# A change to a kernel

A Trainium2 kernel in raw Bass. Each change is traced through the code before it is run; then its result is given, and at the end why.

## The inputs

From the reference program:

~~~python
D_MODEL = 1024
BATCH = 1
SEQ = 512
DEPTH = 2
DEC_BATCH = 8
DEC_SEQ = 8
PAST_LEN = 512
PAGE_SIZE = 128
N_MIXERS = 2
N_NSA_LAYERS = (DEPTH + 1) // 2
N_GDN_LAYERS = DEPTH // 2
NSA_HEAD_DIM = 64
NSA_HEADS = D_MODEL // NSA_HEAD_DIM
NSA_KV_GROUPS = 4
NSA_Q_WIDTH = NSA_HEADS * NSA_HEAD_DIM
NSA_KV_WIDTH = NSA_KV_GROUPS * NSA_HEAD_DIM
NSA_N_KV = 6
NSA_CACHED = 4
NSA_IN = NSA_Q_WIDTH + NSA_N_KV * NSA_KV_WIDTH + 3 * NSA_HEADS
CMP_BLOCK = 32
CMP_STRIDE = 16
SEL_BLOCK = 64
SEL_TOP_N = 8
WINDOW = 512
NSA_Q_BLOCK = 64
FORCE_BONUS = 1e4
REL_BUCKETS = 32
REL_MAX_DIST = 128
GDN_HEAD_K = 128
GDN_HEAD_V = 128
GDN_QK_HEADS = D_MODEL // GDN_HEAD_K
GDN_V_HEADS = 2 * GDN_QK_HEADS
GDN_QK_W = GDN_QK_HEADS * GDN_HEAD_K
GDN_V_W = GDN_V_HEADS * GDN_HEAD_V
GDN_CONV = 4
GDN_CONV_CH = 2 * GDN_QK_W + GDN_V_W
GDN_IN = GDN_CONV_CH + GDN_V_W + 2 * GDN_V_HEADS
GDN_CHUNK = 64
FFN_HIDDEN = 4 * D_MODEL
RMS_EPS = 1e-6
NEG_INF = -1e30
~~~

The reference program's inputs, by name, type and shape:

~~~text
x_prompt: float32 [1, 512, 1024]
x_sample: float32 [8, 8, 1024]
cache_kv: float32 [1, 40, 128, 4, 4, 64]
cache_win: float32 [1, 8, 512, 2, 4, 64]
state_ssm: float32 [1, 8, 16, 128, 128]
state_conv: float32 [1, 8, 3, 4096]
page_table: int32 [8, 4]
rel_bias: float32 [32, 16]
norm_mix: float32 [2, 1024]
norm_ffn: float32 [2, 1024]
norm_final: float32 [1024]
nsa_w_in: float32 [1, 1024, 2608]
nsa_w_out: float32 [1, 1024, 1024]
nsa_cmp_w1: float32 [1, 2, 32, 64, 64]
nsa_cmp_w2: float32 [1, 2, 64, 64]
nsa_cmp_pe: float32 [1, 2, 32, 64]
gdn_w_in: float32 [1, 1024, 6176]
gdn_conv_w: float32 [1, 4, 4096]
gdn_a_log: float32 [1, 16]
gdn_dt_bias: float32 [1, 16]
gdn_norm_w: float32 [1, 128]
gdn_w_out: float32 [1, 2048, 1024]
ffn_w1: float32 [2, 1024, 4096]
ffn_w2: float32 [2, 4096, 1024]
~~~

## The kernel

This version passes the check below. Parts that the changes do not touch are left out, as marked.

~~~python
from contextlib import ExitStack
import numpy as np
import concourse.bass as bass
from concourse import mybir
F32 = mybir.dt.float32
I32 = mybir.dt.int32
ALU = mybir.AluOpType
ACT = mybir.ActivationFunctionType
AX = mybir.AxisListType.X
D = 1024
KD = D // 128
TP = 512
NSEQ, TD = 8, 8
TS = NSEQ * TD
T = TP + TS
PT = TP // 128
H, G, DH = 16, 4, 64
# ... lines 18 to 20 left out
CB, CST = 32, 16
# ... lines 22 to 27 left out
GH, GV = 8, 16
# ... lines 29 to 34 left out
def constants():
# ... lines 36 to 41 left out
    same = (i // 8 == j // 8)
    c["odd_of"], c["even_of"] = (i == (j | 1)), (i == j - j % 2)
# ... lines 44 to 51 stand in the diff
    out["lower_c"], out["upper_c"] = (i >= j).astype(np.float32), (i <= j).astype(np.float32)
    out["ident_c"] = (i == j).astype(np.float32)
# ... lines 54 to 87 left out
def release_semaphores(S, keep=()):
# ... lines 89 to 91 left out
    S.nc.all_engine_barrier(sem_only=True)
    S.held = kept
def keep_busy(S, times, bank, at=0):
    n = (512 - at) // 32
    for _ in range(times):
# ... lines 97 to 114 left out
        self.S, self.kslots = S, kslots
# ... lines 116 to 121 left out
def dense_prefetch(sp, S, nxt, prev=None):
# ... lines 123 to 144 left out
        per = 2 * d.body_groups()
# ... lines 146 to 152 left out
def dense_products(pe, S, d, moving, between=None):
# ... lines 154 to 156 left out
    def group(it, g):
        for ks in range(d.kslots):
# ... lines 159 to 161 left out
            if isinstance(it, int):
                pe.wait_ge(d.loaded[slot], 16 * (it * uses + v // SLOTS + 1))
            else:
                pe.wait_ge(d.loaded[slot], it * (16 * uses) + 16 * (v // SLOTS + 1))
            for m in range(2):
                pair = 2 * (g % 2) + m
                if ks == 0:
                    pe.wait_ge(d.bank_free, it * (2 * gb) + 2 * g + m + 1)
                for k in range(KD):
                    w = S.ring[:, slot, k * 256 + m * 128:k * 256 + m * 128 + 128]
                    x = moving(ks * KD + k)
                    first, last = ks == 0 and k == 0, ks == d.kslots - 1 and k == KD - 1
# ... lines 174 to 180 left out
        for it in range(iters):
# ... lines 182 to 204 left out
def dense_chunks(eng, S, d, emit, after=None, ready=None):
# ... lines 206 to 212 left out
    def body(it, groups):
        for g in range(groups):
            for m in range(2):
                eng.wait_ge(made, it * (2 * gb) + 2 * g + m + 1 + base)
# ... lines 217 to 236 left out
def norm_scalar(act, S, n, arrived=None):
# ... lines 238 to 250 left out
def norm_vector(dve, S, n, between=None):
# ... lines 252 to 271 left out
        S.pages_in = S.sem("pages_in")
# ... lines 273 to 297 left out
    rows = S.rows_dram[0:1, :]
# ... lines 299 to 303 left out
    near, rows = S.near_dram[0:1, :], S.rows_dram[0:1, :]
# ... lines 305 to 352 left out
    high = KD // 2
# ... lines 354 to 375 left out
def nsa_in_stage(S):
    nc = S.nc
    NS = NSEQ + 1
    STR = PAST // CST
    PP = NPG * NS
    HALF = CB // 4
    d = S.dense["nsa_in"]
    sem = S.sem
# ... lines 384 to 397 left out
        w2 = sb("cmp_w2", [128, 2, 128])
# ... lines 399 to 428 left out
        w1 = S.ring[:, 2:4].rearrange("p s (o i c) -> p s o i c", o=2, i=HALF)
# ... lines 430 to 432 left out
        columns = lambda u: NS * STR + (8 if u in (0, 2) else 0)
# ... lines 434 to 842 left out
        sem = S.sem
# ... lines 844 to 847 left out
        turned, turned_out, pv = sem("pa_turned"), sem("pa_turned_out"), sem("pa_pv")
        cmp_read, cstep, cexp, cready = sem("pa_cmp_read"), sem("pa_cstep"), sem("pa_cexp"), sem("pa_cready")
        cpv, o_done, o_out = sem("pa_cpv"), sem("pa_o_done"), sem("pa_o_out")
        S.keys_in, S.rows_in, S.blocks_in = ([sem(f"da_{k}_in{b}") for b in range(KV_BUFFERS)] for k in ("keys", "rows", "blocks"))
        vec, win_set, q_set, newb_set, news_set = sem("da_vec"), sem("da_win_set"), sem("da_q_set"), sem("da_newb_set"), sem("da_news_set")
# ... lines 853 to 872 left out
        slot, at = {}, 0
        for job in range(NJ):
# ... lines 875 to 881 left out
        chunk_no, at = {}, 0
# ... lines 883 to 896 left out
        def blocks_of(g):
            return [(0, i) for i in range(PT)] if g == 0 else (
                [(1, i) for i in range(1, PT)] if g == 1 else [(2, 2), (2, 3), (3, 3)])
# ... lines 900 to 1491 left out
        self.kind, self.part, self.index, self.units = kind, part, index, units
class Ended:
    def __init__(self, product, c11, c22, c21, c12, u3_set, blocks=4):
        self.product, self.blocks = product, blocks
# ... lines 1496 to 1507 left out
    blocks, u = [], 0
    for part in range(2):
# ... lines 1510 to 1520 left out
        sums = x_sum[:].rearrange("p a b t -> p (a b t)").rearrange("p (k t) -> p k t", t=T)
        self.sq = [sums[:, k] for k in range(6)] + [prod[:, 0, k] for k in range(2)]
        self.diag = prod[:, 1].rearrange("p a t -> p (a t)")[:, 0:640].rearrange("p (c t) -> p c t", c=5)
        self.columns = lambda kind: S.rstd[:, 1, 5 * kind:5 * kind + 5]
        flat = S.ps[:].rearrange("p b c -> p (b c)")
        self.sum = lambda c: flat[:, 384 * c:384 * c + 1]
        self.sums = flat[:, 0:1920].rearrange("p (c t) -> p c t", c=5)[:, :, 0]
        self.rows = S.pairs[:, 1]
        sem = lambda name: S.sem(f"final_{name}")
# ... lines 1530 to 1550 left out
    a_ = S.nc.scalar
# ... lines 1552 to 1577 left out
        mm = total(c)
# ... lines 1579 to 1623 left out
    sem = lambda name: S.sem(f"mlp{layer}_{name}")
    blocks = mlp_blocks()
# ... lines 1626 to 1898 left out
def add_seven_stage(S, name, pairs, q, nxt, room=None, back=None, block=None):
    nc = S.nc
    d = S.dense[name]
    sem = lambda k: S.sem(f"{name}_{k}")
    per = pairs // 4
    blocks = [range(per * i, per * i + per) for i in range(4)]
# ... lines 1905 to 1909 left out
        sums = [first_sums[:, 0], first_sums[:, 1], last_sum[:]]
# ... lines 1911 to 2052 left out
def gdn_in_stage(S):
# ... lines 2054 to 2056 left out
    sem = lambda name: S.sem(f"gi_{name}")
    NB = 16
    NT = PT + 1
# ... lines 2060 to 2065 left out
    with ExitStack() as ctx:
# ... lines 2067 to 2078 left out
        w0, w1 = sb("w0", [128, NT, GV]), sb("w1", [128, NT, GV])
# ... lines 2080 to 2095 left out
        gate_mm, gate_row, turned, gate, lut, cumsum_mm, zeroed = (
            sem(k) for k in ("gate_mm", "gate_row", "turned", "gate", "lut", "cumsum_mm", "zeroed"))
# ... lines 2098 to 2271 left out
        def _(act):
# ... lines 2273 to 2277 left out
            def first_tap(n, m):
# ... lines 2279 to 2285 left out
                a_.activation(cv[:, m, 0:CV], pre[:, 2 * (n % 2) + m, 0:CV], ACT.Copy,
                              scale=convw[:, 4 * h:4 * h + 1]).then_inc(tap0, 1)
# ... lines 2288 to 2313 left out
            for n in range(NB + 4):
                base = 4 * (n % 2)
                if n == 1:
                    act.wait_ge(mean_mm, 1)
                    for half in range(2):
                        a_.activation(root_tile[:, half * HT:half * HT + HT], S.ps[:, base + 1 + 2 * half, 0:HT], ACT.Sqrt,
                                      scale=1.0 / D, bias=S.eps[:]).then_inc(root, 1)
# ... lines 2321 to 2350 left out
                if n == 3:
                    act.wait_ge(gate, 5)
                    a_.activation(w1[:], w1[:], ACT.Exp).then_inc(lut, 1)
                    a_.activation(params[:, 0, :], params[:, 0, :], ACT.Exp).then_inc(lut, 1)
                if n == 4:
                    act.wait_ge(gate, 6)
                    a_.activation(w1[:], w1[:], ACT.Ln).then_inc(lut, 1)
# ... lines 2358 to 2365 left out
                if n < NB:
# ... lines 2367 to 2369 left out
                    a_.activation(prod[:, 0, 0:HT], S.ps[:, base, 0:HT], ACT.Copy).then_inc(c11, 1)
# ... lines 2371 to 2377 left out
        def _(pool):
# ... lines 2379 to 2391 left out
            def normalise(n):
                at = 2 * (n % 2)
# ... lines 2394 to 2416 left out
            def keep_last(n):
# ... lines 2418 to 2420 left out
                if n == NB - 1:
                    pool.wait_ge(last_normal, 2)
                    g.tensor_copy(S.conv_tail[:, :, 0:3], p[:, :, TP:TP + 3]).then_inc(last_set, 1)
                    g.tensor_copy(S.conv_tail[:, :, 3:].rearrange("p c (n t) -> p c n t", t=3),
                                  p[:, :, 3 + TP:].rearrange("p c (n t) -> p c n t", t=TD + 3)[:, :, :, TD:]).then_inc(last_set, 1)
                    return
                g.tensor_copy(last3[:, h:h + 2, :], p[:, :, TP:TP + 3]).then_inc(last_set, 1)
                g.tensor_copy(hist[:, h:h + 2, :].rearrange("p c (n t) -> p c n t", t=3),
                              p[:, :, 3 + TP:].rearrange("p c (n t) -> p c n t", t=TD + 3)[:, :, :, TD:]).then_inc(last_set, 1)
# ... lines 2430 to 2442 left out
        def _(dve):
# ... lines 2444 to 2498 left out
            for n in range(NB + 4):
# ... lines 2500 to 2511 left out
                if n == TURN + 1:
                    dve.wait_ge(turned, 1)
# ... lines 2514 to 2569 left out
                    v.tensor_tensor(prod[:, 0, HT:T], u2[:], c, ALU.add).then_inc(c12, 1)
            dve.wait_ge(unit, 16 - LATE)
# ... lines 2572 to 2578 stand in the diff
SHARED = 3 * 4 * HT
def late_root(S, e):
    return {12: S.state[:], 13: S.rstd[:, 0], 14: S.root2[:], 15: S.shared[:, 0:T]}[e]
# ... lines 2582 to 2587 left out
        self.order = {e: {step: i + 1 for i, step in enumerate(names)} for e, names in steps.items()}
        self.sem = {e: S.sem(f"{name}_{e}") for e in steps}
# ... lines 2590 to 2603 stand in the diff
def wait_step(eng, c, e, job, step=None):
# ... lines 2605 to 2612 stand in the diff
    return flat(t, rows)[:, rows * j:rows * j + rows]
def halves(a):
    return a.rearrange("p (h t) -> p h t", h=2)
def seq_total(S, hg, j):
    return S.total_seq[:, :, bass.ds(hg * 4 + j, 1)].broadcast_to([128, NSEQ, 128])
def gdn_stage(S):
    nc = S.nc
    zd, out_d = S.dense["gdn_z"], S.dense["gdn_out"]
    with ExitStack() as ctx:
        sb = lambda name, shape: ctx.enter_context(nc.sbuf_tensor(name, shape, F32))
        sem = S.sem
        state = S.state[:, 0:512].rearrange("p (j v) -> p j v", j=4)
        zs = S.shared[:, 0:ZM_AT].rearrange("p (c t) -> p c t", c=4)
        small = S.shared[:, SMALL_AT:SMALL_AT + 24].rearrange("p (b k j) -> p b k j", b=2, k=3)
        names = ("a", "t", "tt", "u", "qk", "qdec", "kb", "vb", "kdec")
        tiles = sb("gdn_tiles", [128, 2, len(names), 4, 128])
# ... lines 2629 to 2637 stand in the diff
        C = [Counted(S, f"gdn_tile{p}", tile_steps(LEVELS)) for p in range(2)]
        Q = Counted(S, "gdn_seq", tile_steps(SEQ_LEVELS))
# ... lines 2640 to 2646 stand in the diff
        zm_zero, zm_k, zm_q, zm_used = sem("gdn_zm_zero"), sem("gdn_zm_k"), sem("gdn_zm_q"), sem("gdn_zm_used")
        seq_decayed, ue_set, ue_used, seq_mm, seq_add = (
# ... lines 2649 to 2651 left out
        blocks_of = lambda c: 1 if c is Q else 2
# ... lines 2653 to 2670 left out
        def _(sp):
            for hg in range(4):
# ... lines 2673 to 2675 left out
                wait_step(sp, C[1], "vec", hg * 2 + 1, "state3")
                sp.dma_start(S.out["state"][hg], state[:]).then_inc(state_out, 16)
# ... lines 2678 to 2690 left out
        def _(pool):
            g = nc.gpsimd
            def g_rows(c, b, i, job, hg, pr):
                rows = rows_of(c)
                prev, pj = before(b, hg, pr)
                wait_step(pool, prev, "pe", pj, "value" if prev is Q else "kcum")
                mask = S.c("incl_seq" if c is Q else "incl")[0:rows, 0:rows].unsqueeze(1).broadcast_to([rows, 4, rows])
                done(g.tensor_tensor(flat(buf[b]["t"], rows).rearrange("p (j t) -> p j t", j=4), mask,
                                     S.gdec[0:rows, i, 4 * hg:4 * hg + 4].unsqueeze(2).broadcast_to([rows, 4, rows]),
# ... lines 2700 to 2707 stand in the diff
                wait_step(pool, c, "pool", job, "pair_i")
            def first_inverse(c, b, job, name, mask):
# ... lines 2710 to 2716 stand in the diff
                w = wide[b]["qdec"][:, 0:4 * rows].rearrange("p (a e t) -> p a e t", a=2, e=2)
                wait_step(pool, c, "vec", job, "qk0")
                wait_step(pool, c, "act", job, "upto")
                done(g.tensor_tensor(w, w, qkv[:, 0:2, 128 * i:128 * i + rows].unsqueeze(2).broadcast_to([128, 2, 2, rows]),
                                     ALU.mult), c, "pool")
            def query_key(c, b, job):
                rows = rows_of(c)
                w = flat(buf[b]["qk"], rows).rearrange("p (j t) -> p j t", j=4)
# ... lines 2725 to 2730 stand in the diff
                    pool.wait_ge(z_out, 4 * hg + c + 1)
                    o = S.gq[:, 8 * hg + 4 + c]
# ... lines 2733 to 2751 left out
            for hg in range(4):
# ... lines 2753 to 2772 left out
                wait_step(pool, Q, "pe", hg, "value")
# ... lines 2774 to 2779 left out
        def _(pe):
            ident = S.c("ident")
            def tile_products(c, b, i, job, hg, pr, qkv):
                rows = rows_of(c)
                tok = slice(128 * i, 128 * i + rows)
                bank = lambda k: S.ps[0:rows, 4 * b + k, :]
# ... lines 2786 to 2797 left out
                if pr:
                    wait_step(pe, prev, "vec", pj, "state3")
# ... lines 2800 to 2806 left out
            def tile_front(c, b, i, job, hg, pr, qkv):
                rows, blocks = rows_of(c), blocks_of(c)
# ... lines 2809 to 2820 stand in the diff
                    pe.wait_ge(z_out, 4 * hg)
                done(nc.tensor.matmul(bank(3)[:, 0:w], after[0:rows, 0:rows], flat(B["t"], rows), start=True, stop=True), c, "pe")
                wait_step(pe, c, "act", job, "vb")
                done(nc.tensor.matmul(S.ps[:, 4 * b, 0:w], S.ones[0:rows, :], flat(B["t"], rows), start=True, stop=True), c, "pe")
                yield
                wait_step(pe, c, "act", job, "decay")
# ... lines 2827 to 2830 left out
                levels = levels_of(c)
                for n, lv in enumerate(levels):
                    if n == 0:
                        wait_step(pe, c, "act", job, "upto")
                        wait_step(pe, c, "vec", job, "a3")
                        wait_step(pe, c, "pool", job, "t")
# ... lines 2837 to 2887 stand in the diff
                B = buf[b]
                bank = lambda k: S.ps[:, 4 * b + k, :]
                col = lambda j: slice(128 * j, 128 * j + 128)
# ... lines 2891 to 2893 left out
                for j in range(4):
                    mm = nc.tensor.matmul(bank(0)[:, col(j)], inverse[:, b, j, :], B["vb"][:, j, :], start=j == 0, stop=i == 0,
                                          skip_group_check=True)
                if i:
                    yield
                    wait_step(pe, c, "act", job, "kcum")
                    wait_step(pe, C[1 - b], "vec", job if b else job - 1, "state3")
                    for j in range(4):
                        mm = nc.tensor.matmul(bank(0)[:, col(j)], B["a"][:, j, :], state[:, j, :], start=False, stop=True,
                                              skip_group_check=True)
                    done(mm, c, "pe")
                    wait_step(pe, c, "pool", job, "qdec")
                    for j in range(4):
                        mm = nc.tensor.matmul(bank(1)[:, col(j)], B["qdec"][:, j, :], state[:, j, :], start=j == 0,
                                              stop=False, skip_group_check=True)
                    done(mm, c, "pe")
                else:
                    done(mm, c, "pe")
                    wait_step(pe, c, "pe", job, "value")
# ... lines 2913 to 2917 left out
                    mm = nc.tensor.matmul(bank(2)[:, col(j)], B["kdec"][:, j, :], B["u"][:, j, :], start=True, stop=True)
                done(mm, c, "pe")
                wait_step(pe, c, "pool", job, "qk")
                for j in range(4):
                    mm = nc.tensor.matmul(bank(1)[:, col(j)], B["qk"][:, j, :], B["u"][:, j, :], start=i == 0, stop=True,
                                          skip_group_check=True)
# ... lines 2924 to 2930 left out
                    mm = nc.tensor.transpose(S.ps[:, 4 * b + 1, w * j:w * j + w], buf[b]["kb"][r, j, :], ident[r, r])
# ... lines 2932 to 2960 left out
            for hg in range(4):
# ... lines 2962 to 2966 left out
                for pr in range(2):
# ... lines 2968 to 2973 left out
                    first, second = [tile_back(c, b, i, job, norms_before(hg, pr)) for c, b, i, job in jobs(hg, pr)]
# ... lines 2975 to 2987 left out
                B = buf[0]
                wait_step(pe, N[0], "act", 2 * hg + 1, "out")
                pe.wait_ge(seq_in, hg * 16 + 16)
                for j in range(4):
                    cols = slice(128 * j, 128 * j + 128)
                    pe.wait_ge(zm_k, hg * 4 + j + 1)
                    pe.wait_ge(zm_q, hg * 4 + j + 1)
                    for n in range(4):
                        for part in range(2):
                            for s in (n, n + 4):
                                r = 64 * part + 32 * (s // 4)
# ... lines 2999 to 3006 stand in the diff
                wait_step(pe, Q, "pool", hg, "qk")
                for j in range(4):
                    mm = nc.tensor.matmul(S.ps[TS:128, 1, 128 * j:128 * j + 128], head(B["qk"], j, TS), B["u"][0:TS, j, :],
                                          start=False, stop=True, skip_group_check=True)
# ... lines 3011 to 3018 left out
                        mm = nc.tensor.matmul(S.ps[:, 2 * h, :], B["kdec"][r, j, :],
                                              ue[j % 2][r].rearrange("p n v -> p (n v)"), start=True, stop=True)
# ... lines 3021 to 3024 left out
                pe.sem_inc(Q.sem["pe"], 1)
# ... lines 3026 to 3034 left out
        def _(act):
            a_ = nc.scalar
            def tile_front(c, b, i, job, hg, pr):
                rows = rows_of(c)
                B, w = buf[b], 4 * rows
                prev, pj = before(b, hg, pr)
                wait_step(act, c, "pe", job, "vturn")
                wait_step(act, prev, "pe", pj, "value")
                if b and pr == 0:
                    wait_step(act, Q, "pe", hg)
# ... lines 3045 to 3052 left out
            def scaled_keys(c, b, i, job, hg, pr, name, factor):
                rows = rows_of(c)
                wait_step(act, c, "pe", job, "turned")
# ... lines 3056 to 3059 left out
                else:
                    wait_step(act, c, "pool", job, "tt")
                    if pr == 0:
                        wait_step(act, Q, "pe", hg)
                for j in range(4):
                    k = a_.activation(buf[b][name][0:rows, j, :], S.ps[0:rows, 4 * b + 3, 256 + 128 * (j // 2):384 + 128 * (j // 2)],
                                      ACT.Copy, scale=factor[0:rows, i, 4 * hg + j:4 * hg + j + 1])
# ... lines 3067 to 3078 stand in the diff
                yield
            def square(n, c, b, nj):
                r = slice(TS, 128) if n is NQ else slice(0, 128)
# ... lines 3082 to 3087 left out
            def out(n, b, nj, hg, pr):
# ... lines 3089 to 3091 left out
                done(a_.activation(S.gq[:, 8 * h + 4:8 * h + 8, 128 * i:128 * i + w],
                                   S.ps[:, 4 * b + 1, 0:4 * w].rearrange("p (j t) -> p j t", j=4), ACT.Copy,
                                   scale=S.gnormw[:, 0:1]), n, "act")
# ... lines 3095 to 3104 left out
            for hg in range(4):
                for pr in range(3):
# ... lines 3107 to 3115 left out
                    for c, b, i, job in jobs(hg, pr):
                        scaled_keys(c, b, i, job, hg, pr, "kdec", S.rest)
                    for n, _, b, nj in tail:
                        out(n, b, nj, hg, pr)
                    for c, b, i, job in jobs(hg, pr):
# ... lines 3121 to 3127 stand in the diff
                act.wait_ge(zm_zero, 1)
                for j in range(4):
                    act.wait_ge(zm_used, hg * 4 + j + 1)
                    z = a_.activation(bass.AP(S.shared, ZM_AT + 512 * (j % 2), [[SHARED, 128], [128, 2], [32 + TD, 4], [1, TD]]),
                                      S.ps[:, 3, TS * j:TS * j + TS].rearrange("p (a n t) -> p a n t", a=2, t=TD), ACT.Copy, scale=-1.0)
                    z.then_inc(zm_k, 1)
                act.wait_ge(zm_k, hg * 4 + 4)
                act.sem_inc(Q.sem["act"], 1)
                if hg == 3:
                    square(NQ, Q, 0, 3)
# ... lines 3138 to 3143 left out
        def _(dve):
            v = nc.vector
            def pair_weights(c, b, i, job, hg, pr):
                rows = rows_of(c)
# ... lines 3148 to 3159 stand in the diff
                prev, pj = before(b, hg, pr)
                wait_step(dve, c, "act", job, "decay")
                wait_step(dve, c, "pe", job, "kk")
                wait_step(dve, prev, "pe", pj, "value")
# ... lines 3164 to 3167 left out
            def query_key(c, b, job, hg, pr):
# ... lines 3169 to 3173 left out
                if pr == 0:
                    wait_step(dve, Q, "pe", hg)
                qk = S.ps[0:rows, 4 * b + 2, 2 * rows:4 * rows].rearrange("p (a t) -> p a t", a=2).unsqueeze(2).broadcast_to([rows, 2, 2, rows])
                done(v.tensor_tensor(pairs(flat(B_(b, "qk"), rows)), qk, pairs(flat(B_(b, "u"), rows)), ALU.mult), c, "vec")
            B_ = lambda b, k: buf[b][k]
# ... lines 3179 to 3204 stand in the diff
                v.reciprocal(tile, tile).then_inc(late_inverse, 1)
                dve.wait_ge(late_inverse, [*LATE_AT.values()].index(e) + 1)
# ... lines 3207 to 3211 left out
                done(v.tensor_reduce(small[r, b, 0, :], buf[b]["kb"][r], AX, ALU.add), n, "vec")
                yield
                wait_step(dve, n, "vec", nj, "square_sum")
                done(v.tensor_scalar(small[r, b, 1, :], small[r, b, 0, :], 1.0 / 128, EPS, ALU.mult, ALU.add), n, "vec")
# ... lines 3216 to 3220 left out
                done(v.tensor_tensor(buf[b]["kb"][r], S.ps[r, 4 * b + 1, :].rearrange("p (j v) -> p j v", j=4),
                                     small[r, b, 2, :].unsqueeze(2).broadcast_to([r.stop - r.start, 4, 128]), ALU.mult), n, "vec")
                yield
            def tile_back(c, b, i, job, hg):
                bank = lambda k: S.ps[:, 4 * b + k, :].rearrange("p (j v) -> p j v", j=4)
                wait_step(dve, c, "pe", job, "value")
                done(v.tensor_tensor(buf[b]["u"][:], bank(0), S.beta[:, i, 4 * hg:4 * hg + 4].unsqueeze(2).broadcast_to([128, 4, 128]),
                                     ALU.mult), c, "vec")
                wait_step(dve, c, "pe", job, "state_read")
                wait_step(dve, c, "pe", job, "state")
# ... lines 3231 to 3234 left out
                for j in range(4):
                    if i == 0:
                        done(v.tensor_copy(state[:, j, :], bank(2)[:, j, :]), c, "vec")
# ... lines 3238 to 3244 stand in the diff
                for pr in range(3):
                    tail = [norm_sum(n, b, nj) for n, _, b, nj in norms_before(hg, pr)]
# ... lines 3247 to 3268 left out
                B = buf[0]
                dve.wait_ge(zm_zero, 1)
                wait_step(dve, Q, "pool", hg, "qdec")
                qd = wide[0]["qdec"]
                for j in range(4):
                    dve.wait_ge(zm_used, hg * 4 + j + 1)
                    v.tensor_copy(bass.AP(S.shared, ZM_AT + 512 * (j % 2) + 256, [[SHARED, 128], [128, 2], [32 + TD, 4], [1, TD]]),
                                  qd[:, TS * j:TS * j + TS].rearrange("p (a n t) -> p a n t", a=2, t=TD)).then_inc(zm_q, 1)
                wait_step(dve, Q, "pe", hg, "value")
                done(v.tensor_tensor(B["u"][0:TS], S.ps[0:TS, 1, :].rearrange("p (j v) -> p j v", j=4),
                                     S.beta[0:TS, PT, 4 * hg:4 * hg + 4].unsqueeze(2).broadcast_to([TS, 4, 128]), ALU.mult), Q, "vec")
                wait_step(dve, Q, "vec", hg, "u")
                def by_sequence(j):
                    dve.wait_ge(ue_used, hg * 4 + j + 1)
                    v.tensor_tensor(ue[j % 2], B["u"][0:TS, j:j + 1, :].broadcast_to([TS, 4, 128]),
                                    S.c("seq_in_half")[0:TS, :].unsqueeze(2).broadcast_to([TS, 4, 128]), ALU.mult).then_inc(ue_set, 1)
# ... lines 3285 to 3290 left out
                for j in range(4):
# ... lines 3292 to 3294 left out
                    for h in range(2):
                        dve.wait_ge(seq_mm, hg * 8 + 2 * j + h + 1)
                        part = seq_state[:, j, 4 * h:4 * h + 4, :]
# ... lines 3298 to 3305 left out
def build(nc, dram, out):
    S = Tiles()
    S.nc, S.dram, S.out = nc, dram, out
    with ExitStack() as ctx:
        S.held = []
        S.sem = lambda name: new_semaphore(S, name)
        sb = lambda name, shape, dt=F32: ctx.enter_context(nc.sbuf_tensor(name, shape, dt))
        S.ps = ctx.enter_context(nc.psum_tensor("ps", [128, 8, 512], F32))
        S.pairs = S.ps[:].rearrange("p (a b) c -> p a b c", b=2)[:, :, :, 0:HT]
        S.x = sb("x", [128, KD, T])
        S.xn = sb("xn", [128, KD, T])
        S.ring = sb("ring", [128, SLOTS, 8 * 256])
        S.rstd = sb("rstd", [128, 2, T])
        S.ones = sb("ones", [128, 128])
        S.eps = sb("eps", [128, 1])
        S.cst = sb("cst", [128, dram["cst"].shape[1]])
        S.c = lambda name: S.cst[:, CCOL[name][0]:CCOL[name][1]]
        S.normw = sb("normw", [128, 5 * KD])
        S.near_dram = nc.dram_tensor("near_scratch", [H * 128, NEAR], F32)
        S.rows_dram = nc.dram_tensor("rows_scratch", [H * TD, ROW + 1], F32)
        S.gate_dram = nc.dram_tensor("gate_scratch", [TS, 3 * H], F32)
        S.x_dram = nc.dram_tensor("x_scratch", [128, KD * T], F32)
        S.dense = DenseStages(S, {"nsa_in": 1, "gdn_z": 1})
# ... lines 3329 to 3349 left out
        with ExitStack() as gdn:
            sbg = lambda name, shape: gdn.enter_context(nc.sbuf_tensor(name, shape, F32))
            S.gq = sbg("gdn_qkv", [128, 32, T])
            with ExitStack() as gates:
# ... lines 3354 to 3357 left out
                at = CCOL["cmp_mask"][0]
# ... lines 3359 to 3380 left out
def inputs_on_device(v):
# ... lines 3382 to 3411 left out
    w1 = v["nsa_cmp_w1"][0].reshape(2, 2, CST // 2, 2, DH, DH).transpose(3, 4, 0, 2, 1, 5)
    a["cmp_w1"] = np.stack([w1, w1[:, :, :, :, ::-1]], axis=3).reshape(128, 2, 2048)
    w2 = v["nsa_cmp_w2"][0].transpose(1, 0, 2)
# ... lines 3415 to 3419 left out
    rows = np.zeros((2, DH, 2, 2, CST // 2, 8), np.float32)
# ... lines 3421 to 3428 left out
    first = [4 * hg + k for hg, k in ((0, 0), (0, 1), (0, 2), (0, 3), (1, 0), (1, 1), (1, 2), (1, 3), (2, 0), (2, 1), (3, 0),
# ... lines 3430 to 3476 left out
~~~

## The check

Each version is built for the chip and then run in the instruction-level simulator with its race detector on. The run must end, and the outputs must be finite and agree with the reference within bounds. A version can fail by a data race, a semaphore race, a deadlock, NaN or inf, wrong values, a read of memory that it has not written, or a refusal by the build. The simulator fills memory that was never written with NaN and refuses most reads of bytes that still belong to an earlier tile.

## Change 1, to the kernel above

~~~diff
--- before.py
+++ after.py
@@ -44,8 +44,8 @@
     c["incl_seq"] = c["incl"] & same
     c["after_seq"] = c["after"] & same
     out = {k: v.astype(np.float32) for k, v in c.items()}
-    i, j = i % 64, j[:, 0:64]
-    for b in (2, 4, 8, 16, 32):
+    i, j = i % 32, j[:, 0:32]
+    for b in (2, 4, 8, 16):
         m = (i // (2 * b) == j // (2 * b)) & ((i // b) % 2 == 1) & ((j // b) % 2 == 0)
         out[f"merge{b}"] = -m.astype(np.float32)
     out["pair_c"] = -((i // 2 == j // 2) & (i != j)).astype(np.float32)
@@ -2572,7 +2572,7 @@
 NORM_TURN = 4
 LATE = 4
 LATE_AT = {(0, 0): 12, (0, 1): 15, (1, 0): 13, (1, 1): 14}
-LEVELS = (2, 4, 8, 16, 32)
+LEVELS = (2, 4, 8, 16)
 SEQ_LEVELS = (2, 4)
 ZM_AT = 4 * T
 SMALL_AT = ZM_AT + NSEQ * 128
@@ -2590,14 +2590,14 @@
 def tile_steps(levels):
     seq = levels == SEQ_LEVELS
     pe = ["vturn", "kk", "diff", "upto_row", "turned"]
-    vec = ["w0"] + ([] if seq else ["w1"]) + ["a0", "a1", "a2", "a3"]
+    vec = ["w0", "w1"] + ([] if seq else ["w2", "w3"]) + ["a0", "a1", "a2", "a3"]
     for n, b in enumerate(levels):
         pe += [f"p{b}", f"q{b}"]
-        vec += [f"u{b}"] + (["qk0"] if n == 0 else []) + ([] if seq and b == levels[-1] else [f"i{b}"]) + [f"it{b}"]
-    pe += ["kcum", "value", "out", "state"] if seq else ["p64", "q64", "kcum", "value", "state_read", "state", "out"]
-    vec += ["u"] if seq else ["u64", "u", "state0", "state1", "state2", "state3"]
-    act = ["vb", "decay", "upto", "kdec", "kb"] + ([] if seq else ["first", "high", "low"]) + ["kcum"]
-    return {"pe": pe, "vec": vec, "act": act, "pool": ["g_rows", "pair", "pair_i", "t", "tt", "qk", "qdec"]}
+        vec += [f"u{b}"] + (["qk0"] if n == 0 else []) + [f"i{b}"]
+    pe += ["kcum", "value", "out", "state"] if seq else ["p32", "q32", "p64", "q64", "kcum", "value", "state_read", "state", "out"]
+    vec += ["u"] if seq else ["u32", "t10", "u64", "u", "state0", "state1", "state2", "state3"]
+    act = ["vb", "decay", "upto", "kdec", "kb"] + ([] if seq else ["td0", "td1", "d0", "d1", "d2", "d3", "mid0", "mid1", "low"]) + ["kcum"]
+    return {"pe": pe, "vec": vec, "act": act, "pool": ["g_rows", "pair", "pair_i", "t", "tt", "qk"] + ([] if seq else ["corner"]) + ["qdec"]}
 NORM_STEPS = {"pe": ["out_turned"], "vec": ["square_sum", "mean", "rstd", "normed"], "act": ["square", "root", "out"]}
 def done(instr, c, e):
     instr.then_inc(c.sem[e], 1)
@@ -2605,8 +2605,10 @@
     n = len(c.order[e])
     k = 0 if step is None else c.order[e][step]
     eng.wait_ge(c.sem[e], job * n + (n + k))
-def compact(t, rows):
-    return t[0:rows].rearrange("p j t -> p (j t)")[:, 0:256].rearrange("p (j t) -> p j t", j=4)
+def compact(t, rows, at=0):
+    return t[0:rows].rearrange("p j t -> p (j t)")[:, at:at + 128].rearrange("p (j t) -> p j t", j=4)
+def quarters(rows):
+    return [slice(32 * q, 32 * q + 32) for q in range(rows // 32)]
 def flat(t, rows):
     return t[0:rows].rearrange("p j t -> p (j t)")[:, 0:4 * rows]
 def head(t, j, rows):
@@ -2629,9 +2631,10 @@
         buf = [{k: tiles[:, p, n] for n, k in enumerate(names)} for p in range(2)]
         wide = [{k: b[k].rearrange("p j t -> p (j t)") for k in names} for b in buf]
         inverse = tiles[:, :, names.index("tt")]
-        turned = lambda b, rows: wide[b]["t"][0:rows, 256:512].rearrange("p (j t) -> p j t", j=4)
+        turned = lambda b, rows: compact(buf[b]["t"], rows, 128)
+        update = lambda b, rows: compact(buf[b]["t"], rows, 256)
         pair = lambda b, rows: compact(buf[b]["kdec"], rows)
-        first_u = lambda b, rows: inverse[0:rows, b, :, 64:128]
+        quarter64 = lambda b, h: wide[b]["u"][h, 0:256].rearrange("p (j t) -> p j t", j=4)
         seq_state = S.x[:].rearrange("p k t -> p (k t)")[:, 0:4 * NSEQ * 128].rearrange("p (j n v) -> p j n v", j=4, n=NSEQ)
         zm = S.shared[:, ZM_AT:SMALL_AT].rearrange("p (j e n t) -> p j e n t", j=2, e=2, n=NSEQ)
         ue = [buf[1][k][0:TS] for k in ("vb", "qk")]
@@ -2640,7 +2643,7 @@
         N = [Counted(S, f"gdn_norm{p}", NORM_STEPS) for p in range(2)]
         NQ = Counted(S, "gdn_norm_seq", NORM_STEPS)
         xn_ready, z_out, gated = sem("gdn_xn_ready"), sem("gdn_z_out"), sem("gdn_gated")
-        upper_zero = sem("gdn_upper_zero")
+        corner_zero = sem("gdn_corner_zero")
         late_inverse, late_unit = sem("gdn_late_inverse"), sem("gdn_late_unit")
         state_out, seq_in, seq_out = sem("gdn_state_out"), sem("gdn_seq_in"), sem("gdn_seq_out")
         S.seq_stored = (seq_out, 64)
@@ -2700,8 +2703,8 @@
                                      ALU.mult), c, "pool")
             def pairs(c, b, job):
                 rows = rows_of(c)
-                wide_c = lambda name: S.c(name)[0:rows].unsqueeze(1).broadcast_to([rows, 4, 64])
-                wait_step(pool, c, "vec", job, "w0" if c is Q else "w1")
+                wide_c = lambda name: S.c(name)[0:rows].unsqueeze(1).broadcast_to([rows, 4, 32])
+                wait_step(pool, c, "vec", job, "w1" if c is Q else "w3")
                 done(g.tensor_tensor(pair(b, rows), pair(b, rows), wide_c("pair_c"), ALU.mult), c, "pool")
                 wait_step(pool, c, "pool", job, "pair")
                 done(g.tensor_tensor(pair(b, rows), pair(b, rows), wide_c("ident_c"), ALU.add), c, "pool")
@@ -2710,7 +2713,7 @@
                 rows = rows_of(c)
                 wait_step(pool, c, "pe", job, "upto_row")
                 out = compact(buf[b]["t"], rows) if name == "t" else turned(b, rows)
-                done(g.tensor_tensor(out, pair(b, rows), S.c(mask)[0:rows].unsqueeze(1).broadcast_to([rows, 4, 64]), ALU.mult),
+                done(g.tensor_tensor(out, pair(b, rows), S.c(mask)[0:rows].unsqueeze(1).broadcast_to([rows, 4, 32]), ALU.mult),
                      c, "pool")
             def query_decay(c, b, i, job, qkv):
                 rows = rows_of(c)
@@ -2725,6 +2728,8 @@
                 mask = S.c("incl_seq" if c is Q else "incl")[0:rows, 0:rows].unsqueeze(1).broadcast_to([rows, 4, rows])
                 wait_step(pool, c, "vec", job, "qk0")
                 done(g.tensor_tensor(w, w, mask, ALU.mult), c, "pool")
+                if c is not Q:
+                    done(g.memset(quarter64(b, slice(0, 32))[:, :, 32:64], 0.0), c, "pool")
             def gate(hg):
                 wait_step(pool, NQ, "act", hg, "out")
                 for c in range(4):
@@ -2809,12 +2814,12 @@
                 tok = slice(128 * i, 128 * i + rows)
                 bank = lambda k: S.ps[0:rows, 4 * b + k, :]
                 B, w = buf[b], 4 * rows
-                t, tt, u = compact(B["t"], rows), turned(b, rows), compact(B["u"], rows)
+                t, tt, u = compact(B["t"], rows), turned(b, rows), update(b, rows)
                 after = S.c("after_seq" if c is Q else "after")
                 prev, pj = before(b, hg, pr)
-                a = lambda j, r, s: flat(B["a"], rows)[64 * r:64 * r + 64, rows * j + 64 * s:rows * j + 64 * s + 64]
-                part = lambda x, j, r: x[64 * r:64 * r + 64, j, :]
-                to = lambda k, j, r, at=0: S.ps[64 * r:64 * r + 64, 4 * b + k, at + 64 * j:at + 64 * j + 64]
+                a = lambda j, r, s: flat(B["a"], rows)[r, rows * j + s.start:rows * j + s.stop]
+                to = lambda k, j, r, at=0: S.ps[r, 4 * b + k, at + 32 * j:at + 32 * j + 32]
+                low, high = slice(0, 64), slice(64, 128)
                 wait_step(pe, c, "pool", job, "g_rows")
                 wait_step(pe, prev, "act", pj, "kcum")
                 if b and pr == 0 and hg:
@@ -2837,51 +2842,67 @@
                     else:
                         wait_step(pe, c, "vec", job, f"i{levels[n - 1]}")
                     for j in range(4):
-                        for r in range(blocks):
-                            mm = nc.tensor.matmul(to(0, j, r), a(j, r, r), part(t, j, r), start=True, stop=True)
+                        for r in quarters(rows):
+                            mm = nc.tensor.matmul(to(0, j, r), a(j, r, r), t[r, j, :], start=True, stop=True)
                     done(mm, c, "pe")
                     yield
                     wait_step(pe, c, "vec", job, f"u{lv}")
                     if n == 0:
                         wait_step(pe, c, "pool", job, "tt")
-                    else:
-                        wait_step(pe, c, "vec", job, f"it{levels[n - 1]}")
                     if not (c is Q and n == 1):
                         for j in range(4):
-                            for r in range(1 if lv == LEVELS[-1] else blocks):
-                                nc.tensor.matmul(to(0, j, r, 256), part(tt, j, r), part(u if n else first_u(b, rows), j, r), start=True, stop=True)
+                            for r in quarters(rows):
+                                nc.tensor.matmul(to(0, j, r, 256), tt[r, j, :], u[r, j, :], start=True, stop=True)
                     if n == 0:
                         yield
                         wait_step(pe, c, "vec", job, "qk0")
                     for j in range(4):
-                        for r in range(blocks):
-                            mm = nc.tensor.matmul(to(2, j, r), part(u if n else first_u(b, rows), j, r), part(tt, j, r),
-                                                  start=True, stop=True)
+                        for r in quarters(rows):
+                            mm = nc.tensor.matmul(to(2, j, r), u[r, j, :], tt[r, j, :], start=True, stop=True)
                     done(mm, c, "pe")
                     yield
                 if c is not Q:
-                    wait_step(pe, c, "vec", job, "i32")
+                    q4 = quarters(128)
+                    wait_step(pe, c, "vec", job, "i16")
                     for j in range(4):
-                        mm = nc.tensor.matmul(to(0, j, 1), a(j, 0, 1), part(t, j, 0), start=True, stop=True)
+                        for r in (0, 2):
+                            mm = nc.tensor.matmul(to(0, j, q4[r + 1]), a(j, q4[r], q4[r + 1]), t[q4[r], j, :], start=True, stop=True)
+                    done(mm, c, "pe")
+                    yield
+                    wait_step(pe, c, "vec", job, "u32")
+                    for j in range(4):
+                        nc.tensor.matmul(to(2, j, q4[1]), tt[q4[1], j, :], u[q4[1], j, :], start=True, stop=True)
+                        for r in (0, 2):
+                            mm = nc.tensor.matmul(to(2, j, q4[r], 128), u[q4[r + 1], j, :], tt[q4[r + 1], j, :], start=True, stop=True)
+                    done(mm, c, "pe")
+                    yield
+                    wait_step(pe, c, "vec", job, "t10")
+                    wait_step(pe, c, "act", job, "td1")
+                    wait_step(pe, c, "pool", job, "corner")
+                    for j in range(4):
+                        mm = nc.tensor.matmul(S.ps[high, 4 * b, 64 * j:64 * j + 64], a(j, low, high), quarter64(b, low)[:, j, :], start=True, stop=True)
                     done(mm, c, "pe")
                     yield
                     wait_step(pe, c, "vec", job, "u64")
+                    wait_step(pe, c, "act", job, "mid1")
+                    pe.wait_ge(corner_zero, 3)
                     for j in range(4):
-                        mm = nc.tensor.matmul(to(2, j, 0), part(u, j, 1), part(tt, j, 1), start=True, stop=True)
+                        mm = nc.tensor.matmul(S.ps[low, 4 * b + 2, 256 + 64 * j:320 + 64 * j], quarter64(b, high)[:, j, :], inverse[high, b, j, high],
+                                              start=True, stop=True)
                     done(mm, c, "pe")
                     yield
                     wait_step(pe, c, "act", job, "low")
-                    pe.wait_ge(upper_zero, 1)
                     for j in range(4):
                         mm = nc.tensor.matmul(S.ps[:, 4 * b + 3, 128 * j:128 * j + 128], B["kb"][:, j, :], inverse[:, b, j, :],
                                               start=True, stop=True)
                     done(mm, c, "pe")
                 else:
                     wait_step(pe, c, "act", job, "kb")
-                    wait_step(pe, c, "vec", job, f"it{levels[-1]}")
+                    wait_step(pe, c, "vec", job, f"i{levels[-1]}")
                     for j in range(4):
-                        mm = nc.tensor.matmul(S.ps[:, 4 * b + 3, 64 * j:64 * j + 64], B["kb"][0:64, j, :], part(tt, j, 0),
-                                              start=True, stop=True)
+                        for r in quarters(TS):
+                            mm = nc.tensor.matmul(S.ps[:, 4 * b + 3, 64 * j + r.start:64 * j + r.stop], B["kb"][r, j, :], tt[r, j, :],
+                                                  start=True, stop=True)
                     done(mm, c, "pe")
                 yield
             def tile_back(c, b, i, job, before_it):
@@ -2999,8 +3020,9 @@
                                 mm = nc.tensor.matmul(S.ps[r:r + 32, 1, cols], zm[:, j % 2, part, s, :], seq_state[:, j, s, :],
                                                       start=j == 0 and n == 0, stop=False, skip_group_check=True)
                     mm.then_inc(zm_used, 1)
-                    mm = nc.tensor.matmul(S.ps[0:TS, 1, cols], turned(0, TS)[:, j, :], B["vb"][0:TS, j, :], start=False,
-                                          stop=True, skip_group_check=True)
+                    for r in quarters(TS):
+                        mm = nc.tensor.matmul(S.ps[r, 1, cols], turned(0, TS)[r, j, :], B["vb"][r, j, :], start=False,
+                                              stop=True, skip_group_check=True)
                 done(mm, Q, "pe")
                 fill(1)
                 wait_step(pe, Q, "vec", hg, "u")
@@ -3067,12 +3089,19 @@
                 done(k, c, "act")
             def tile_end(c, b, job):
                 B = buf[b]
-                wait_step(act, c, "vec", job, "it32")
-                for r in range(2):
-                    h = slice(64 * r, 64 * r + 64)
-                    done(a_.activation(inverse[h, b, :, h], turned(b, 128)[h], ACT.Copy), c, "act")
+                q4 = quarters(128)
+                wait_step(act, c, "vec", job, "i16")
+                for q in range(2):
+                    done(a_.activation(quarter64(b, q4[q])[:, :, q4[q]], compact(B["t"], 128)[q4[q]], ACT.Copy), c, "act")
+                for q in q4:
+                    done(a_.activation(inverse[q, b, :, q], turned(b, 128)[q], ACT.Copy), c, "act")
+                yield
+                wait_step(act, c, "pe", job, "q32")
+                for q in (0, 2):
+                    done(a_.activation(inverse[q4[q], b, :, q4[q + 1]], S.ps[q4[q], 4 * b + 2, 128:256].rearrange("p (j t) -> p j t", j=4), ACT.Copy), c, "act")
+                yield
                 wait_step(act, c, "pe", job, "q64")
-                done(a_.activation(inverse[0:64, b, :, 64:128], S.ps[0:64, 4 * b + 2, 0:256].rearrange("p (j t) -> p j t", j=4), ACT.Copy), c, "act")
+                done(a_.activation(inverse[0:64, b, :, 64:128], S.ps[0:64, 4 * b + 2, 256:512].rearrange("p (j t) -> p j t", j=4), ACT.Copy), c, "act")
                 yield
                 wait_step(act, c, "pe", job, "kcum")
                 done(a_.activation(wide[b]["a"], S.ps[:, 4 * b + 3, :], ACT.Copy, scale=-1.0), c, "act")
@@ -3121,7 +3150,7 @@
                         scaled_keys(c, b, i, job, hg, pr, "kb", S.upto)
                     if pr < 2:
                         ends = [tile_end(c, b, job) for c, b, i, job in jobs(hg, pr)]
-                        for _ in range(2):
+                        for _ in range(4):
                             for f in ends:
                                 next(f)
                 wait_step(act, Q, "pe", hg, "kcum")
@@ -3148,12 +3177,11 @@
                 prev, pj = before(b, hg, pr)
                 wait_step(dve, c, "pe", job, "kk")
                 wait_step(dve, prev, "pe", pj)
-                for r in range(blocks_of(c)):
-                    h = slice(64 * r, 64 * r + 64)
+                for h in quarters(rows):
                     kk = S.ps[h, 4 * b + 2, 0:2 * rows].rearrange("p (a t) -> p a t", a=2)[:, :, h].unsqueeze(2)
                     w = S.pairw[h, i, 4 * hg:4 * hg + 4].rearrange("p (a e) -> p a e", a=2).unsqueeze(3)
                     done(v.tensor_tensor(pair(b, rows)[h].rearrange("p (a e) t -> p a e t", a=2),
-                                         kk.broadcast_to([64, 2, 2, 64]), w.broadcast_to([64, 2, 2, 64]), ALU.mult), c, "vec")
+                                         kk.broadcast_to([32, 2, 2, 32]), w.broadcast_to([32, 2, 2, 32]), ALU.mult), c, "vec")
             def front(c, b, i, job, hg, pr):
                 rows = rows_of(c)
                 B = buf[b]
@@ -3179,26 +3207,35 @@
             def merge(c, b, i, job, hg, pr):
                 rows = rows_of(c)
                 B = buf[b]
-                t, tt, u = compact(B["t"], rows), turned(b, rows), compact(B["u"], rows)
-                bank = lambda k, at=0: S.ps[0:rows, 4 * b + k, at:at + 256].rearrange("p (j t) -> p j t", j=4)
+                tt, u = turned(b, rows), update(b, rows)
+                both = wide[b]["t"][0:rows, 0:256].rearrange("p (k c) -> p k c", k=2)
+                bank = lambda k, at=0: S.ps[0:rows, 4 * b + k, at:at + 128].rearrange("p (j t) -> p j t", j=4)
                 levels = levels_of(c)
                 for n, lv in enumerate(levels):
                     wait_step(dve, c, "pe", job, f"p{lv}")
-                    done(v.tensor_tensor(u if n else first_u(b, rows), bank(0), S.c(f"merge{lv}")[0:rows].unsqueeze(1).broadcast_to([rows, 4, 64]), ALU.mult),
-                         c, "vec")
+                    done(v.tensor_tensor(u, bank(0), S.c(f"merge{lv}")[0:rows].unsqueeze(1).broadcast_to([rows, 4, 32]), ALU.mult), c, "vec")
                     yield
                     wait_step(dve, c, "pe", job, f"q{lv}")
                     if n == 0:
                         wait_step(dve, c, "pool", job, "tt")
-                    if not (c is Q and n == 1):
-                        h = slice(0, 64 if lv == LEVELS[-1] else rows)
-                        done(v.tensor_tensor(t[h], t[h], bank(0, 256)[h], ALU.add), c, "vec")
-                    done(v.tensor_tensor(tt, tt, bank(2), ALU.add), c, "vec")
-                    wait_step(dve, c, "vec", job, f"it{lv}")
+                    if c is Q and n == 1:
+                        done(v.tensor_tensor(tt, tt, bank(2), ALU.add), c, "vec")
+                    else:
+                        sums = bass.AP(S.ps, 512 * 4 * b + 256, [[4096, rows], [768, 2], [1, 128]])
+                        done(v.tensor_tensor(both, both, sums, ALU.add), c, "vec")
+                    wait_step(dve, c, "vec", job, f"i{lv}")
                     yield
                 if c is not Q:
+                    q1 = slice(32, 64)
+                    wait_step(dve, c, "pe", job, "p32")
+                    done(v.tensor_scalar(u, bank(0), -1.0, None, ALU.mult), c, "vec")
+                    yield
+                    wait_step(dve, c, "pe", job, "q32")
+                    done(v.tensor_copy(quarter64(b, q1)[:, :, 0:32], bank(2)[q1]), c, "vec")
+                    yield
                     wait_step(dve, c, "pe", job, "p64")
-                    done(v.tensor_scalar(u[64:128], bank(0)[64:128], -1.0, None, ALU.mult), c, "vec")
+                    done(v.tensor_scalar(quarter64(b, slice(64, 128)), S.ps[64:128, 4 * b, 0:256].rearrange("p (j t) -> p j t", j=4), -1.0, None,
+                                         ALU.mult), c, "vec")
                     yield
             def unit_length(e):
                 c, tile = unit_chunk(e), late_root(S, e)
@@ -3238,7 +3275,9 @@
                     else:
                         done(v.scalar_tensor_tensor(out=state[:, j, :], in0=state[:, j, :], scalar=S.total[:, i, 4 * hg + j:4 * hg + j + 1],
                                                     in1=bank(2)[:, j, :], op0=ALU.mult, op1=ALU.add), c, "vec")
-            v.memset(inverse[64:128, :, :, 0:64], 0.0).then_inc(upper_zero, 1)
+            v.memset(inverse[64:128, :, :, 0:64], 0.0).then_inc(corner_zero, 1)
+            v.memset(inverse[32:64, :, :, 0:32], 0.0).then_inc(corner_zero, 1)
+            v.memset(inverse[96:128, :, :, 64:96], 0.0).then_inc(corner_zero, 1)
             for c in (*C, Q, *N, NQ):
                 dve.sem_inc(c.sem["vec"], len(c.order["vec"]))
             for hg in range(4):
~~~

### Trace

1. Hunks in order.
 - Constants: compact masks become 128x32, merge masks stop at 16.
 - `LEVELS` drops 32.
 - `tile_steps`: new names w2, w3, t10, td0, td1, d0..d3, mid0, mid1, corner; the `it` names go.
 - `compact` takes an offset; `quarters` is new.
 - `turned` is t[128:256], `update` is t[256:384], `quarter64` is u[0:256] per head 64 wide; `first_u` goes.
 - Semaphore `corner_zero` replaces `upper_zero`.
 - Pool: w1/w3 wait, width 32, corner memset.
 - PE: 32-row products, two new merge products, Q's kcum and value split by quarter.
 - ACT `tile_end`: four yields.
 - DVE: quarter weights, joint t/tt add, u32, t10, u64, three memsets.

2. Do the increments match the names? Tile vec: w0..w3 from four quarters, a0..a3, u2, qk0, i2, u4, i4, u8, i8, u16, i16, u32, t10, u64, u, state0..3. `merge` gives one `done` for u and one for i per level, then three. Q has two quarters, w0 and w1, and at n == 1 the single tt add is i4. ACT: two td, four d, two mid, low, kcum, in listed order. Pool: qk, then `memset` under `if c is not Q`, then qdec. PE: p32, q32, p64, q64, kcum. They agree, and `wait_step` scales by `len(c.order[e])`.

3. Do the generators still end where the loops expect? PE front: before, 10+1 level yields and 3 after; now 8+1 and 5: 14 both times. DVE merge: 11 before, 8+3 now. ACT: four yields against `range(4)`. The drivers with left-out bodies keep their counts.

4. Joint add: `bass.AP(S.ps, 512 * 4 * b + 256, [[4096, rows], [768, 2], [1, 128]])`. For b=0, offset 256 is bank 0 column 256; 256+768=1024 is bank 2 column 0. The PE wrote `to(0, j, r, 256)` (256..383) and `to(2, j, r)` (0..127). `both` splits t[0:256] into t and tt. For b=1 the start is 2304, bank 4 column 256, then bank 6. Only one tensor input is in PSUM. Partition step 4096 is one row. Correct.

5. Does `update` in t[256:384] hit live bytes? `g_rows` fills t for the PE's diff and upto_row. `first_inverse` waits for `upto_row`, and p2 waits for pool "t", so DVE u2 is later than both reads. For the next level, the DVE writes u4 after p4, which the PE issued after waiting for i2, which itself followed q2. That reuse is ordered by `wait_step(pe, c, "vec", job, f"i{levels[n - 1]}")`.

6. The u buffer. Before, it held decay until qk0. The corner memset follows `wait_step(pool, c, "vec", job, "qk0")`; it writes partitions 0..31, columns 32..63 of each 64. ACT td0 writes columns 0..31 there after i16, td1 writes partitions 32..63 columns 32..63, and t10 writes columns 0..31 of the same partitions. Pool/ACT and ACT/DVE are unordered but the bytes are disjoint. The PE reads all four at p64 after waits for t10, td1 and corner. No byte of the 64x64 block is missing.

7. Values of the merge. p32: A's block [q0 rows, q1 columns], transposed by the product, times T0, into quadrant 1; likewise 2 to 3. `u32` negates all rows; quadrants 0 and 2 hold finite p16 results and are not read afterwards. q32: tt[q1] as stationary gives T1·u, the lower block; u as stationary with tt gives its transpose in quadrant 0 at column 128, quadrant 2 likewise. mid puts these at inverse[q0, q1] and inverse[q2, q3]. p64 uses the whole 64-block T; q64 uses u^T times inverse[high, high], whose lower left is the zero from the third memset. `pe.wait_ge(corner_zero, 3)` covers it. The kcum read of inverse[32:64, 0:32] is also covered. Whether a left-out line writes "tt" elsewhere is not shown; printed lines do not.

8. PSUM sharing at q32. DVE t10 reads bank 2 partitions 32..63 while ACT mid reads 0..31 and then 64..95. The Trainium skill's PSUM page says collisions are per bank and 32-partition quadrant, and different quadrants run clean. These are different quadrants. q64 writes bank 2 low after `mid1` and `u64`, the latter after t10. p64 writes bank 0 high after t10, which follows u32's read. Low reads 256..511 after q64. Ordered.

9. Row tiles on the PE. In the level products each 32-row tile writes its own quadrant. p32: row tile 0 to quadrant 1, tile 2 to 3. q32: tile 1 to quadrants 1 and 0, tile 3 to 2. No two row tiles share a quadrant in those groups. Q's value: tile 0 to quadrant 0, tile 1 to quadrant 1, with the full-height zm products between heads.
 Q's kcum differs: `S.ps[:, 4 * b + 3, 64 * j + r.start:64 * j + r.stop], B["kb"][r, j, :], tt[r, j, :]`. K is 32, M is 128. For j=0, row tile 0 writes all four quadrants of bank 3, columns 0..31, and row tile 1 writes the same quadrants, columns 32..63, with no wait between. The PSUM page states that two row tiles of one tiling mode writing one bank and quadrant collide on the chip, and that software has to keep them apart. Columns and values are right (sequences of 8 never cross 32), with no accumulation. The open point is whether the simulator's detector treats two instructions of one in-order queue as a conflict; the Trainium skill does not say.

10. Could the new PE wait for ACT cause a cycle? p64 now needs td1, and ACT reaches `tile_end` after kdec, norm `out` and kb. kb needs only turned, which is early. `out` needs the norm transposes; the PE's placement of them is left out, though `NORM_TURN = 4` suggests an early step, ahead of p64. td needs i16, which needs only q16 and no ACT step. mid needs q32, issued before p64. In `ends` the two tiles alternate stages, as on the PE. The corner wait needs Pool past query_key; its dependence is qk0, early, but the driver is left out.

11. Remaining accesses. Weights: `[32, 2, 2, 32]` on both operands against kk's [:, :, h] of 32 columns, consistent. Masks: `i % 32` with 32 columns matches every `broadcast_to([rows, 4, 32])`. No printed use of merge32 is left. `inverse` diagonal copies follow i16, and u32 writes only t[256:384], apart from `turned`. The next g_rows waits for kcum, which follows low, hence the td and d reads. Start partitions are 0, 32, 64, 96.

12. Weighing. Counts, layout, algebra and waits close. The riskiest new access is Q's kcum split over two row tiles into one bank; the PE's program order and disjoint columns close it for values, but the chip's rule does not. The riskiest new SBUF read, p64's 64x64 block, is closed by the waits for t10, td1 and corner. A pass is the likelier forecast; a failure would most probably be a reported bank conflict at kcum, or a cycle through left-out drivers.

Verdict before the run: it passes the check (chance of passing: 66 in 100).

### Result

The version failed with a data race.

~~~text
PsumBankConflict: PSUM bank conflict (core 0): PE WRITE(ps) and the earlier PE WRITE(ps) both use PSUM bank 3, partitions 0-31, and nothing orders them: the earlier instruction is PE instruction #4386 and engine PE is only synchronized with PE instructions through #4383. PSUM collision: two Tensor Engine matmuls from different row tiles (stationary operands at SBUF partitions 0 and 32, tiling mode 32x128) write the same PSUM bank quadrant (partitions 0-127 and 0-127) without ordering. The PE array runs different row tiles of one tiling mode concurrently; on trn2 this is NRT error 1004 (PSUM_COLLISION) at 4 or more fp32 columns per matmul and silently wrong sums at 1-2 columns.
Prior Instruction I-13085 :  PE Matmult wait:S[gdn_seq_vec]>=23 out=[dt.float32@ps_set+1536:[[4096, 128], [1, 32]]] in=[dt.float32@gdn_tiles_set+640:[[9216, 32], [1, 32]], dt.float32@gdn_tiles_set+3072:[[9216, 32], [1, 128]]] start_tensor_calc=True stop_tensor_calc=True tile_size=(32, 128) tile_position=(0, 0) 
Current Instruction I-13086 :  PE Matmult out=[dt.float32@ps_set+1568:[[4096, 128], [1, 32]]] in=[dt.float32@gdn_tiles_set+295552:[[9216, 32], [1, 32]], dt.float32@gdn_tiles_set+297984:[[9216, 32], [1, 128]]] start_tensor_calc=True stop_tensor_calc=True tile_size=(32, 128) tile_position=(32, 0) 
~~~

## Trying a fix

Step 9 found it: with `j` at 0, `ps_set+1536` and `ps_set+1568` are columns 0 and 32 of bank 3, written by Q's kcum row tiles 0 and 32. The repair must make the second tile wait for the first; one new PE step supplies that.

~~~diff
--- before.py
+++ after.py
@@ -2595,5 +2595,5 @@
         pe += [f"p{b}", f"q{b}"]
         vec += [f"u{b}"] + (["qk0"] if n == 0 else []) + [f"i{b}"]
-    pe += ["kcum", "value", "out", "state"] if seq else ["p32", "q32", "p64", "q64", "kcum", "value", "state_read", "state", "out"]
+    pe += ["kcum0", "kcum", "value", "out", "state"] if seq else ["p32", "q32", "p64", "q64", "kcum", "value", "state_read", "state", "out"]
     vec += ["u"] if seq else ["u32", "t10", "u64", "u", "state0", "state1", "state2", "state3"]
     act = ["vb", "decay", "upto", "kdec", "kb"] + ([] if seq else ["td0", "td1", "d0", "d1", "d2", "d3", "mid0", "mid1", "low"]) + ["kcum"]
@@ -2900,8 +2900,11 @@
                     wait_step(pe, c, "act", job, "kb")
                     wait_step(pe, c, "vec", job, f"i{levels[-1]}")
-                    for j in range(4):
-                        for r in quarters(TS):
+                    for r in quarters(TS):
+                        for j in range(4):
                             mm = nc.tensor.matmul(S.ps[:, 4 * b + 3, 64 * j + r.start:64 * j + r.stop], B["kb"][r, j, :], tt[r, j, :],
                                                   start=True, stop=True)
+                        if r.start == 0:
+                            done(mm, c, "pe")
+                            wait_step(pe, c, "pe", job, "kcum0")
                     done(mm, c, "pe")
                 yield
~~~

All four row-tile-0 products now end before row tile 32 starts, so bank 3 has one row tile at a time. Columns stay disjoint. The name `kcum0` matches one extra `done`, and `wait_step` scales every Q count with it; a literal count in a left-out line would break. The PE waits only for its own issued work, so no cycle. A hidden fault in Q's value or later steps is the main risk. Chance of passing: 84 in 100.

The patched version passed the check.

The run confirms that one ordering step for Q's `kcum` removes the conflict and that no second fault shows in the simulator; the patched version was not run on a chip. It cures the fault and gives up the overlap of the two row tiles. "The repair must make the second tile wait" is too strong: one K = 64 product with a zero-padded `tt` would also do. The patch also rests on left-out lines that may count Q's PE steps; the run showed no break there.

## Why change 1 failed

The deciding rule is stated by the message and by the Trainium skill's PSUM page: different row tiles of one tiling mode must not write one bank and quadrant without synchronization, and disjoint columns do not help. The parent kernel was safe because `B["kb"][0:64, j, :]` put the products of all four heads on the same row tile. A chip would be harmed as well: each output has 32 fp32 columns, and the page gives error 1004 from 4 columns up.

The trace in hindsight. Step 9 found the exact pair and the chip's rule, then reopened it as a question about the simulator's detector. The PSUM page puts the ordering on software, and the check includes a race detector, so the missing wait was enough to forecast a failure.

Step 12 then said that program order and disjoint columns "close it for values", and added "but the chip's rule does not". The second half is right. The first half is not a safe claim about the chip: the page measured a raised error at 4 or more columns and silently wrong sums at 1-2. The step forecast a pass against the trace's own finding.

Step 10 says that i16 needs "no ACT step". The chain's first product waits for `wait_step(pe, c, "act", job, "upto")`; that step comes earlier on ACT, so no cycle follows. The step also says that kb "needs only turned"; `scaled_keys` has a branch whose lines are partly left out, so the printed code does not show that. The cycle feared through left-out drivers did not appear in the patched version.

The recounts in steps 2, 3 and 4 hold.

To carry over. When matmuls run on different row tiles, as when one is split along the contraction, list the bank and the quadrants that each of them writes. Two row tiles of one tiling mode that write one bank and quadrant, with nothing but queue order between them, can collide, whatever their columns.
